# Hybrid trunk: Strassen projections, attention, state-space and convolution branches, residual norm

A Trainium2 kernel in Tile, and a series of changes to it. Each change is traced through the code, then its result is given.

The kernel projects normalised input through large weight matrices, runs attention, state-space and convolution branches, merges them, and adds the result to the input before a final RMS norm. Several large products use a Strassen scheme in which `strassen` accumulates seven products in eight PSUM banks, with every operand split into a high and a low float32r part. Weight pieces are loaded ahead in the fixed order `seq` by `next_piece`, up to `PLA` pieces in advance and never past `state["limit"]`. TensorE multiplies, VectorE and ScalarE split weights and drain the banks, and GpSimd issues many of the DMAs. The pools hand out slots by tag, and the dependencies tracked on the tiles order the engines.

## The inputs

The reference program's inputs, by name, type and shape:

~~~text
x: float32 [1, 512, 2048]
norm_w: float32 [1, 2048]
w_in: float32 [1, 2048, 20496]
diff_lambda: float32 [1, 4, 64]
diff_subln_w: float32 [1, 128]
swa_sinks: float32 [1, 16]
ssd_conv_w: float32 [1, 4, 1536]
ssd_conv_b: float32 [1, 1536]
ssd_dt_bias: float32 [1, 16]
ssd_a_log: float32 [1, 16]
ssd_d: float32 [1, 16]
ssd_norm_w: float32 [1, 1024]
conf_conv_w: float32 [1, 31, 1024]
conf_conv_b: float32 [1, 1024]
conf_ln_w: float32 [1, 1024]
conf_ln_b: float32 [1, 1024]
w_branch: float32 [1, 4, 1024, 2048]
w_out: float32 [1, 2048, 2048]
rel_bias: float32 [32, 24]
final_norm_w: float32 [2048]
~~~

## The kernel

This version passes the check below. Parts that the changes do not touch are left out, as marked.

~~~python
import math
from contextlib import ExitStack
import numpy as np
import concourse.bass as bass
import concourse.tile as tile
from concourse import mybir
from concourse._compat import with_exitstack
from concourse.masks import make_identity, make_upper_triangular
F32 = mybir.dt.float32
F32R = mybir.dt.float32r
AF = mybir.ActivationFunctionType
ALU = mybir.AluOpType
AX = mybir.AxisListType
PSUM = bass.MemoryType.PSUM
DRAM = bass.MemoryType.DRAM
P = 128
S = 512
D = 2048
NT = S // P
KT = D // P
BW = 1024
NB = BW // P
EPS = 1e-6
BIG = -1e30
LAM_INIT = 0.8 - 0.6 * math.exp(-0.3 * 0)
AQ, AK, AV, AG = 0, 1024, 2048, 3072
BQ, BK, BV, BG = 4096, 5120, 5376, 5632
CX, CB, CC = 6656, 7680, 7936
CDT, CZ = 8192, 8208
DV, DGT, DG = 9232, 10256, 11280
MG = 12304
N_IN = MG + 4 * D
KH = KT // 2
NGATE = 4 * D // (2 * S)
NGROUP = NGATE + 1
BRANCHES = (2, 3, 0, 1)
EARLY = (CB, CC, CB + P, CC + P, CX, CX + P)
PLA = 6
TCKW = {"schedule_with_timeline_sim": True}
def rest(st, gi):
    return (1, 2) if gi == 0 else (2, 0, 1) if (st, gi) == ("h", NGROUP - 1) else (0, 1, 2)
def build_sequence():
    seq = []
    def proj(col):
        for half in range(2):
            seq.append(("p", col, half))
# ... lines 47 to 49 left out
    def first_products(st):
        for r in range(2):
            for kp in range(KH // 2):
                seq.append(("s0", st, r, kp))
    def groups(st, n):
        for gi in range(n):
            for k in range(KH):
                seq.append(("s1", st, gi, k))
            for r in rest(st, gi):
                for kp in range(KH // 2):
                    seq.append(("s2", st, gi, r, kp))
# ... lines 61 to 97 left out
def hybrid_trunk(ctx, tc, x, norm_w, w_in, diff_lambda, diff_subln_w, swa_sinks, ssd_conv_w,
# ... lines 99 to 101 left out
    V, A, G, T = nc.vector, nc.scalar, nc.gpsimd, nc.tensor
    pools = {}
    def open_pool(name, bufs=1, side="left", **kw):
        pools[name] = tc.tile_pool(name=name, bufs=bufs, side=side, reuse_waits="tile", **kw)
        return pools[name].__enter__()
    def close_pool(*names):
        for name in names:
            pools.pop(name).__exit__(None, None, None)
    const = ctx.enter_context(tc.tile_pool(name="const", bufs=1, side="left"))
    sp = ctx.enter_context(tc.tile_pool(name="sp", bufs=4, side="left"))
    ps = ctx.enter_context(tc.tile_pool(name="ps", bufs=1, space=PSUM))
    dram = ctx.enter_context(tc.tile_pool(name="dram", bufs=1, space=DRAM))
# ... lines 114 to 117 left out
    def next_phase(name):
        if phase:
            close_pool(phase.pop())
        phase.append(name)
        return open_pool(name)
    def acc_tile():
        return ps.tile([P, S], F32, tag="acc", bufs=3, name="acc")
    def tr_tile():
        return ps.tile([P, S], F32, tag="tr", bufs=2, name="tr")
    def s_tile(m):
        return ps.tile([P, S], F32, tag=f"s{m}", name=f"s{m}")
    def o_tile():
        return ps.tile([P, S], F32, tag="o", name="o")
    def tmp(n=S):
        return tp.tile([P, S], F32, tag="t", name="t")[:, :n]
    def early(n=S):
        return tp.tile([P, 516], F32, tag="ev", name="ev")[:, :n]
    def keep(tag):
        return yp.tile([P, S], F32, tag=tag, name="keep_" + tag)
    def hold(dt=F32):
        return tp.tile([P, S], dt, tag="hd", bufs=6, name="hd")
    def split(src, hi, lo):
        A.copy(hi, src)
        V.tensor_tensor(lo, src, hi.bitcast(F32), op=ALU.subtract)
# ... lines 142 to 144 left out
    ident = const.tile([P, P], F32, name="ident")
    make_identity(nc, ident)
    mhalf = const.tile([P, 8], F32, name="mhalf")
    G.memset(mhalf, -0.5)
    tri = const.tile([P, P], F32, name="tri")
    ones = const.tile([P, P], F32, name="ones")
    rows = tmp(3 * P).rearrange("p (a b) -> p a b", a=3)
    def pow_rstd(dst, src, n, scale):
        u = sp.tile([P, 8], F32, tag="pw", name="pw")
        V.tensor_scalar(u[:, :n], src, scale, EPS, op0=ALU.mult, op1=ALU.add)
        G.tensor_tensor(dst, u[:, :n], mhalf[:, :n], op=ALU.pow)
    def row_of_tokens(cols4):
        pt = tr_tile()
        for t in range(NT):
            T.matmul(pt[:, t * P:(t + 1) * P], lhsT=cols4[:, t:t + 1].to_broadcast([P, P]), rhs=ident,
                     start=True, stop=True)
        return pt
# ... lines 162 to 171 left out
    def columns(st, gi):
        if st == "m":
            return gi * S, gi * S + 2 * S
        if gi == NGATE:
            return AV, AV + S
        c = MG + gi // 2 * D + gi % 2 * S
        return c, c + 2 * S
    def halves_of(sh, *srcs, tag="w"):
        hi = (wp if tag == "w" else mgw).tile(sh, F32R, tag=tag + "h", name="wh")
        lo = (wp if tag == "w" else mgw).tile(sh, F32R, tag=tag + "l", name="wl")
        if len(srcs) == 1:
            A.copy(hi, srcs[0])
            V.tensor_tensor(lo, srcs[0], hi.bitcast(F32), op=ALU.subtract)
        else:
            for j, src in enumerate(srcs):
                A.copy(hi[:, j], src)
            for j, src in enumerate(srcs):
                V.tensor_tensor(lo[:, j], src, hi[:, j].bitcast(F32), op=ALU.subtract)
        return hi, lo
    def strassen_piece(key):
# ... lines 192 to 195 left out
        if key[0] == "s1":
            k = key[3]
            if k % 2 == 0:
                y = mgw.tile(sh, F32, tag="vr", name="vr")
                nc.sync.dma_start(y, wv[:, KH + k:KH + k + 2, n2:n2 + S])
                t2s[st, gi, k // 2] = (mgt.tile(sh, F32, tag="t2", name="t2"), y)
            t2, y = t2s[st, gi, k // 2]
            x = wp.tile(sh, F32, tag="wr", name="wr")
# ... lines 204 to 217 left out
        if key[0] == "s0":
            x = wp.tile(sh, F32, tag="wr", name="wr")
            nc.sync.dma_start(x, wv[:, r * KH + 2 * kp:r * KH + 2 * kp + 2, n1:n1 + S])
            return halves_of(sh, x)
        if r == 1 and gi == 0:
            x = wp.tile(sh, F32, tag="wr", name="wr")
# ... lines 224 to 229 left out
        x = wp.tile(sh, F32, tag="wr", name="wr")
# ... lines 231 to 235 left out
    def make_piece(i):
# ... lines 237 to 248 left out
        raw = wp.tile(sh, F32, tag="wr", name="wr")
        nc.sync.dma_start(raw, src)
        hi = wp.tile(sh, F32R, tag="wh", name="wh")
        lo = wp.tile(sh, F32R, tag="wl", name="wl")
        A.copy(hi, raw)
        V.tensor_tensor(lo, raw, hi.bitcast(F32), op=ALU.subtract)
        pieces[i] = (hi, lo)
    def next_piece(key):
        i = state["used"]
        assert seq[i] == key, (seq[i], key)
        state["used"] += 1
        while state["made"] < min(len(seq), i + PLA + 1, state["limit"]):
            make_piece(state["made"])
            state["made"] += 1
        return pieces.pop(i)
    banks = [acc_tile, acc_tile, acc_tile, lambda: s_tile(0), lambda: s_tile(1), tr_tile, tr_tile, o_tile]
    nwc = const.tile([P, KT], F32, name="nwc")
# ... lines 266 to 268 left out
    hhq = [hp.tile([P, 4, S], F32R, tag="hh", name="hh") for _ in range(4)]
    hlq = [hp.tile([P, 4, S], F32R, tag="hl", name="hl") for _ in range(4)]
    hh = [hhq[k // 4][:, k % 4, :] for k in range(KT)]
    hl = [hlq[k // 4][:, k % 4, :] for k in range(KT)]
    ssq = const.tile([P, NT, 4], F32, name="ssq")
    rst = const.tile([P, NT], F32, name="rst")
    rb = const.tile([P, S], F32, name="rb")
    xv = x[0].rearrange("(t p) c -> p t c", p=P)
    xt = []
    def load_x(q):
        xq = []
        for a in range(2):
            xa = ph.tile([P, 2, S], F32, tag="x", bufs=8, name="xt")
            nc.sync.dma_start(xa, xv[:, 2 * a:2 * a + 2, q * S:(q + 1) * S])
            xq += [xa[:, 0], xa[:, 1]]
        xt.append(xq)
# ... lines 285 to 316 left out
    sst = const.tile([P, NT], F32, name="sst")
# ... lines 318 to 322 left out
    def bcast_row(ap, n, name):
        t = const.tile([P, n], F32, name=name)
        nc.sync.dma_start(t, bass.AP(ap.tensor, ap.offset, [[0, P], [1, n]]))
        return t
    VR = [("cb", ssd_conv_b, 12), ("fb", conf_conv_b, 8), ("lw", conf_ln_w, 8),
# ... lines 328 to 333 left out
    NV = base
# ... lines 335 to 337 left out
    cols = const.tile([P, NV + 248], F32, name="cols")
# ... lines 339 to 345 left out
    def col(nm, i):
        return cols[:, off[nm] + i:off[nm] + i + 1]
    def gemm(acc, keys, xs):
        n = 0
        last = len(keys) * 8 - 1
        for key in keys:
            wh, wl = next_piece(key)
            for k in range(8):
                xh, xl = xs[n]
                T.matmul(acc, lhsT=wh[:, k, :], rhs=xh, start=(n == 0), stop=False)
                T.matmul(acc, lhsT=wh[:, k, :], rhs=xl, start=False, stop=False)
                T.matmul(acc, lhsT=wl[:, k, :], rhs=xh, start=False, stop=(n == last))
                n += 1
    hx = list(zip(hh, hl))
    def proj(c, bank=None):
        acc = bank() if bank else acc_tile()
        gemm(acc, [("p", c, 0), ("p", c, 1)], hx)
        return acc
    gate_d = dram.tile([4, NT, P, D], F32, name="gate_d")
    val_d = dram.tile([NT, P, BW], F32, name="val_d")
    y_d = dram.tile([4, NB, P, S], F32, name="y_d")
    raw_d = dram.tile([len(EARLY), P, S], F32, name="raw_d")
    silu_d = dram.tile([3, NB, P, S], F32, name="silu_d")
    a21_d = dram.tile([2, KH // 2, P, 2, S // 2], F32R, name="a21_d")
    H2 = S // 2
    close_pool(phase.pop(), "tp")
    sab = open_pool("sab")
    mgw = open_pool("mgw", 2, "right")
    mgt = open_pool("mgt", 4, "right")
    mge = open_pool("mge", 3, "right")
    state["limit"] = first_up
    sums, aq = {}, {"h": (hhq, hlq)}
    for n in (1, 2, 3):
        sh, sl = (sab.tile([P, KH, H2], F32R, name=f"s{n}{o}") for o in "hl")
        for kp in range(KH // 2):
            sums["h", n, kp] = sh[:, 2 * kp:2 * kp + 2], sl[:, 2 * kp:2 * kp + 2]
    def put(hi, lo, src):
        A.copy(hi, src)
        V.tensor_tensor(lo, src, hi.bitcast(F32), op=ALU.subtract)
    def whole(dst, hi, lo):
        V.tensor_tensor(dst, hi.bitcast(F32), lo.bitcast(F32), op=ALU.add)
    def make_sums(kp):
        x1, x2 = ev_pair(), ev_pair()
        q, rows2 = kp // 2, slice(kp % 2 * 2, kp % 2 * 2 + 2)
        whole(x1, hhq[q][:, rows2], hlq[q][:, rows2])
        a11, a21, a22, s2 = x1[:, :, :H2], x1[:, :, H2:], x2[:, :, :H2], x2[:, :, H2:]
        whole(a22, hhq[q + 2][:, rows2, H2:], hlq[q + 2][:, rows2, H2:])
        V.tensor_tensor(a22, a21, a22, op=ALU.add)
        V.tensor_tensor(s2, a22, a11, op=ALU.subtract)
        V.tensor_tensor(a21, a11, a21, op=ALU.subtract)
        for n, src in ((2, s2), (3, a21), (1, a22)):
            put(*sums["h", n, kp], src)
    def make_s4(kp):
        x = ev_pair()
        q, rows2 = kp // 2, slice(kp % 2 * 2, kp % 2 * 2 + 2)
        for part, o in ((hhq, 0), (hlq, 1)):
            G.dma_start(a21_d[o, kp], part[q][:, rows2, H2:])
        whole(x[:, :, :H2], hhq[q + 2][:, rows2, :H2], hlq[q + 2][:, rows2, :H2])
        whole(x[:, :, H2:], *sums["h", 2, kp])
        V.tensor_tensor(x[:, :, :H2], x[:, :, :H2], x[:, :, H2:], op=ALU.subtract)
        put(hhq[q][:, rows2, H2:], hlq[q][:, rows2, H2:], x[:, :, :H2])
    def stat(st, n, k, t):
        if n == 4 and st == "h" or n == 3 and st == "m":
            return block(st, k, t, 1)
        c = slice(t * P, (t + 1) * P)
        if st == "m" and n < 3:
            c = slice((n - 1) * H2 + t * P, (n - 1) * H2 + (t + 1) * P)
            return [part[:, c] for part in sums["m", k]]
        return [part[:, k % 2, c] for part in sums[st, n, k // 2]]
    def block(st, k, t, half):
        c = slice(half * H2 + t * P, half * H2 + (t + 1) * P)
        return [part[k // 4][:, k % 4, c] for part in aq[st]]
    def mm3(acc, x, w, first, last):
        T.matmul(acc, lhsT=x[0], rhs=w[0], start=first, stop=False)
        T.matmul(acc, lhsT=x[0], rhs=w[1], start=False, stop=False)
        T.matmul(acc, lhsT=x[1], rhs=w[0], start=False, stop=last)
    def ev_pair():
        return mge.tile([P, 2, S], F32, tag="e", name="e")
    def gate_place(gi, half, right, a, last):
        d = a if a is not None and last else ev_pair()
        return [d[:, 0], d[:, 1]]
    def gate(gi, half, t, right, dst, a, bank, spare):
        tt = half * 2 + t
        src = bank
        if a is not None:
            V.tensor_tensor(dst, a, bank, op=ALU.add)
            src = dst
        if gi == NGATE:
            A.activation(dst, src, AF.Copy, scale=rst[:, tt:tt + 1])
            G.dma_start(val_d[tt][:, right * S:(right + 1) * S], dst)
            return
        n = gi % 2 * S + right * 2 * S
        A.activation(dst, src, AF.Sigmoid, scale=rst[:, tt:tt + 1])
        G.dma_start(gate_d[gi // 2, tt][:, n:n + S], dst)
    def early_proj(i, bank, dst):
        acc = proj(EARLY[i], bank) if bank else first[i]
        V.tensor_tensor(dst, acc, rb, op=ALU.mult)
        G.dma_start(raw_d[i], dst)
    def first_products(st, between):
        u2 = ev_pair()
        ba = [acc_tile(), acc_tile()]
        for r in range(2):
            for kp in range(KH // 2):
                wh, wl = next_piece(("s0", st, r, kp))
                for j in range(2):
                    k = 2 * kp + j
                    for t in range(2):
                        x = block(st, r * KH + k, t, 0)
                        for a, b in ((x[0], wh), (x[0], wl), (x[1], wh)):
                            T.matmul(ba[t], lhsT=a, rhs=b[:, j], start=(r == 0 and k == 0 and a is x[0] and b is wh),
                                     stop=(k == KH - 1 and a is x[1]), skip_group_check=True)
            if r == 0:
                for t in range(2):
                    A.copy(u2[:, t], ba[t])
        between(ba)
        return ba, u2
    def first_of_h(ba):
        make_sums(0)
        u = ev_pair()
        for t in range(2):
            gate(0, 0, t, 0, u[:, t], None, ba[t], None)
        for i in range(2, len(EARLY), 2):
            e = ev_pair()
            early_proj(i, o_tile, e[:, 0])
            early_proj(i + 1, tr_tile, e[:, 1])
            make_sums(i // 2)
        make_sums(3)
    def restore():
        for kp in range(KH // 2):
            for part, o in zip((hhq, hlq), range(2)):
                G.dma_start(part[kp // 2][:, kp % 2 * 2:kp % 2 * 2 + 2, H2:], a21_d[o, kp])
    def strassen(st, gi, place, finish, between, after_sums=None):
        if gi == 0:
            ba, u2 = first_products(st, between)
        else:
            ba = [acc_tile(), acc_tile()]
        bc = [s_tile(0), s_tile(1)]
        bd = [tr_tile(), tr_tile()]
        bb = [acc_tile(), o_tile()]
        for k in range(KH):
            (xh, xl), (yh, yl) = next_piece(("s1", st, gi, k))
            ends = (k == 0, k == KH - 1)
            for bank, x, w in ((ba, lambda t: block(st, k, t, 0), (xh[0], xl[0])),
                               (bc, lambda t: stat(st, 2, k, t), (yh[:, 0], yl[:, 0])),
                               (bd, lambda t: stat(st, 3, k, t), (yh[:, 1], yl[:, 1])),
                               (bb, lambda t: stat(st, 1, k, t), (xh[1], xl[1]))):
                if w[0] is not None:
                    for t in range(2):
                        mm3(bank[t], x(t), w, *ends)
        if after_sums is not None:
            after_sums()
        if gi > 0:
            u2 = ev_pair()
            for t in range(2):
                A.copy(u2[:, t], ba[t])
        u3 = ev_pair()
        for t in range(2):
            V.tensor_tensor(u2[:, t], u2[:, t], bc[t], op=ALU.add)
        for t in range(2):
            V.tensor_tensor(u3[:, t], u2[:, t], bd[t], op=ALU.add)
        d = place(gi, 1, 1, u3, True)
        for t in range(2):
            finish(gi, 1, t, 1, d[t], u3[:, t], bb[t], bc[t])
        for r in rest(st, gi):
            bank, a = (ba, bd, bb)[r], (u2 if r else None)
            d = place(gi, r % 2, r // 2, a, r == rest(st, gi)[-1])
            for kp in range(KH // 2):
                wh, wl = next_piece(("s2", st, gi, r, kp))
                for j in range(2):
                    k = 2 * kp + j
                    for t in range(2):
                        x = stat(st, 4, k, t) if r == 2 else block(st, KH + k, t, r)
                        T.matmul(bank[t], lhsT=x[0], rhs=wh[:, j], start=False, stop=False, skip_group_check=True)
                        T.matmul(bank[t], lhsT=x[0], rhs=wl[:, j], start=False, stop=False, skip_group_check=True)
                        T.matmul(bank[t], lhsT=x[1], rhs=wh[:, j], start=False, stop=(k == KH - 1),
                                 skip_group_check=True)
            if (st, gi, r) == ("h", 0, 1):
                for kp in range(KH // 2):
                    make_s4(kp)
            if (st, gi) == ("h", NGROUP - 1) and r == 2:
                restore()
            for t in range(2):
                finish(gi, r % 2, t, r // 2, d[t], None if a is None else a[:, t], bank[t], bank[t])
    e = ev_pair()
    for i in range(2):
        early_proj(i, None, e[:, i])
    for gi in range(NGROUP):
        strassen("h", gi, gate_place, gate, first_of_h)
    close_pool("mge", "mgt", "mgw", "sab")
    yp = open_pool("yp", NB, "right")
    tp = open_pool("tp", 4, "right")
    ml = open_pool("ml", 2, "right")
    def silu_of(acc, dst):
        sg = early()
        V.tensor_tensor(dst, acc, rb, op=ALU.mult)
        A.activation(sg, dst, AF.Sigmoid)
        V.tensor_tensor(dst, dst, sg, op=ALU.mult)
    alog = bcast_row(ssd_a_log, 16, "alog")
    dtb = bcast_row(ssd_dt_bias, 16, "dtb")
    drow = bcast_row(ssd_d, 16, "drow")
    neg_a = const.tile([P, 16], F32, name="neg_a")
    dcol = const.tile([P, 8], F32, name="dcol")
    dt = const.tile([P, 4, 16], F32, name="dt")
    acum = const.tile([P, 64], F32, name="acum")
    cdec = const.tile([P, 4, 16], F32, name="cdec")
    sdec = const.tile([P, 4, 16], F32, name="sdec")
    acum_d = dram.tile([64, P], F32, name="acum_d")
    def load_dt():
        raw = early(KT * 16).rearrange("p (k c) -> p k c", k=KT)
        nc.sync.dma_start(raw, w_in_v[:, :, CDT:CDT + 16])
        w = ph.tile([P, KT, P], F32R, tag="se", bufs=2, name="dtw")
        A.copy(w[:, :, 0:16], raw)
        V.tensor_tensor(w[:, :, 16:32], raw, w[:, :, 0:16].bitcast(F32), op=ALU.subtract)
        A.copy(w[:, :, 32:P].rearrange("p k (c n) -> p k c n", n=16), raw.unsqueeze(2).to_broadcast([P, KT, 6, 16]))
        return w
    def do_dt(w):
        acc = acc_tile()
        for k in range(KT):
            T.matmul(acc, lhsT=w[:, k, :], rhs=hh[k], start=(k == 0), stop=False)
            T.matmul(acc, lhsT=w[:, k, :], rhs=hl[k], start=False, stop=(k == KT - 1))
        draw = tmp()
        V.tensor_tensor(draw[:32], acc[:32], rb[:32], op=ALU.mult)
        pt = tr_tile()
        for t in range(NT):
            T.transpose(pt[:, t * 32:(t + 1) * 32], draw[:32, t * P:(t + 1) * P], ident[:32, :32])
        ptv = pt[:, :P].rearrange("p (t c) -> p t c", t=NT)
        lo = ph.tile([P, 64], F32, tag="d64", bufs=8, name="d64").rearrange("p (t c) -> p t c", t=NT)
        V.tensor_copy(lo, ptv[:, :, 16:32])
        v = ph.tile([P, 64], F32, tag="d64", bufs=8, name="d64").rearrange("p (t c) -> p t c", t=NT)
        V.tensor_tensor(v, ptv[:, :, 0:16], lo, op=ALU.add)
        V.tensor_tensor(v, v, dtb.unsqueeze(1).to_broadcast([P, NT, 16]), op=ALU.add)
        nabs = ph.tile([P, 64], F32, tag="d64", bufs=8, name="d64").rearrange("p (t c) -> p t c", t=NT)
        V.tensor_scalar(nabs, v, -1.0, None, op0=ALU.mult)
        V.tensor_tensor(nabs, nabs, v, op=ALU.min)
        u = ph.tile([P, 64], F32, tag="d64", bufs=8, name="d64").rearrange("p (t c) -> p t c", t=NT)
        A.activation(u, nabs, AF.Exp)
        den = ph.tile([P, 64], F32, tag="d64", bufs=8, name="d64").rearrange("p (t c) -> p t c", t=NT)
# ... lines 583 to 585 left out
        V.tensor_tensor(s1, u, den, op=ALU.mult)
        s2 = den
        V.tensor_tensor(s2, s1, s1, op=ALU.mult)
        pl = nabs
        V.tensor_scalar(pl, s2, 2.0 / 17, 2.0 / 15, op0=ALU.mult, op1=ALU.add)
# ... lines 591 to 598 left out
        da = ph.tile([P, 64], F32, tag="d64", bufs=8, name="d64").rearrange("p (t c) -> p t c", t=NT)
# ... lines 600 to 615 left out
        for hf in range(2):
            V.tensor_copy(dcol[hf * 64:(hf + 1) * 64, :], dv[hf * 64:(hf + 1) * 64, :, hf])
    def conv4(c0, ch, dst):
        pad = early(S + 3)
        G.memset(pad[:, 0:3], 0.0)
# ... lines 621 to 633 left out
    for g in range(2):
        sz = []
        def gate_z():
            z = keep("yl")
            silu_of(proj(CZ + (g * 4 + len(sz)) * P), z)
            sz.append(z)
# ... lines 640 to 656 left out
        xdt = ph.tile([P, NT, S], F32, tag="xdt", name="xdt")
        xdec = ph.tile([P, NT - 1, S], F32, tag="xdec", name="xdec")
# ... lines 659 to 675 left out
        pa = ml.tile([P, 2, S], F32, tag="ml", name="prev_a")
        pb = ml.tile([P, S], F32, tag="ml", name="prev_b")
# ... lines 678 to 691 left out
        for t in range(NT):
            se = ph.tile([P, 2, 8, P], F32, tag="se", bufs=2, name="se")
# ... lines 694 to 736 left out
        rs = sp.tile([P, 8], F32, tag="rs", name="rs")
# ... lines 738 to 743 left out
    def stored_silu(i, c, w):
        sg = hold()
        silu_of(proj(w + c * P), sg)
        G.dma_start(silu_d[i, c], sg)
# ... lines 748 to 756 left out
    csum = ph.tile([P, S], F32, tag="csum", name="csum")
    taps = []
    def run_taps(n):
        for _ in range(min(n, len(taps))):
            taps.pop(0)()
    def conv_taps(c, pad, y):
        def tap(j):
            w = cols[:, NV + j * 8 + c:NV + j * 8 + c + 1]
            if j == 0:
                V.tensor_scalar(y, pad[:, 0:S], w, col("fb", c), op0=ALU.mult, op1=ALU.add)
            else:
                V.scalar_tensor_tensor(y, pad[:, j:j + S], w, y, op0=ALU.mult, op1=ALU.add)
            if j == 30 and c == 0:
                G.tensor_copy(csum, y)
            elif j == 30:
                G.tensor_tensor(csum, csum, y, op=ALU.add)
        return [lambda j=j: tap(j) for j in range(31)]
    for c in range(NB):
# ... lines 775 to 777 left out
        pad = ph.tile([P, 544], F32, tag="pad", bufs=3, name="pad")[:, :S + 30]
# ... lines 779 to 808 left out
    rs = sp.tile([P, 8], F32, tag="rs", name="rs")
    pow_rstd(rs[:, :4], pt[:, :4], 4, 1.0 / BW)
    rd = row_of_tokens(rs)
    rbs = ph.tile([P, S], F32, tag="rbs", name="rbs")
# ... lines 813 to 815 left out
    for c in range(NB):
        sg = hold()
        G.dma_start(sg, silu_d[0, c])
        u = ph.tile([P, S], F32, tag="u", bufs=4, name="u")
        V.tensor_tensor(u, cv[c], rbs, op=ALU.mult)
        s2 = ph.tile([P, S], F32, tag="s2", bufs=4, name="s2")
# ... lines 822 to 827 left out
    rel = const.tile([P, 24], F32, name="rel")
    nc.sync.dma_start(rel[:32], rel_bias)
    nc.sync.dma_start(rel[32:34], ext)
    vec_d = dram.tile([24, 640], F32, name="vec_d")
# ... lines 832 to 840 left out
    def reversed_blocks(ap):
        (ps_, pn), (st, _) = ap.ap
        return bass.AP(ap.tensor, ap.offset + st * (P - 1), [[ps_, pn], [st * P, NT], [-st, P]])
    def blocks(ap):
        return ap.rearrange("p (t r) -> p t r", t=NT)
    def halves(m):
        return slice(m * 64, (m + 1) * 64), slice((1 - m) * 64, (2 - m) * 64)
    def queries(acc, at):
        qs = []
        for m in range(2):
# ... lines 851 to 855 left out
            t = ph.tile([P, S], F32R, tag="qs", bufs=4, name="qs")
# ... lines 857 to 860 left out
    def keys(k, kk, kl):
        for m in range(2):
            own, other = halves(m)
            A.copy(kk[m][own], k[own])
            G.tensor_scalar(kk[m][other], k[own], 1.0, None, op0=ALU.mult)
            V.tensor_tensor(kl[m][own], k[own], kk[m][own].bitcast(F32), op=ALU.subtract)
            A.copy(kl[m][other], kl[m][own].bitcast(F32))
    def scores(dst, qs, i, kk, kl, k0, n):
        q = qs[:, i * P:(i + 1) * P]
        T.matmul(dst[:, :n], lhsT=q, rhs=kk[:, k0:k0 + n], start=True, stop=False)
        T.matmul(dst[:, :n], lhsT=q, rhs=kl[:, k0:k0 + n], start=False, stop=True)
    def toeplitz(dst, head, start, n):
        G.dma_start(dst, bass.AP(vec_d.tensor, vec_d.offset + head * 640 + start, [[1, P], [1, n]]))
    dl = tmp(256)
# ... lines 875 to 878 left out
    l2 = const.tile([P, 2], F32, name="l2")
    V.tensor_reduce(l2, lp, axis=AX.X, op=ALU.add)
    A.activation(l2, l2, AF.Exp)
    nlam = const.tile([P, 1], F32, name="nlam")
    V.tensor_tensor(nlam, l2[:, 1:2], l2[:, 0:1], op=ALU.subtract)
    V.tensor_scalar(nlam, nlam, -LAM_INIT, None, op0=ALU.add)
    slw = const.tile([P, 1], F32, name="slw")
    V.tensor_scalar(slw, col("sl", 0), 1.0 - LAM_INIT, None, op0=ALU.mult)
    for h in range(8):
        tb = ph.tile([P, S], F32, tag="tb", bufs=2, name="tb")
# ... lines 889 to 898 left out
        ss = sp.tile([P, 8], F32, tag="ss", name="ss")
        for i in range(NT):
            n = (i + 1) * P
            mx = sp.tile([P, 2], F32, tag="mx", name="mx")
            sm = sp.tile([P, 2], F32, tag="sm", name="sm")
            pr = ph.tile([P, 2, S], F32, tag="pp", bufs=3, name="pr")[:, :, :n]
# ... lines 905 to 919 left out
            aT = ph.tile([P, S], F32, tag="aT", bufs=3, name="aT")
# ... lines 921 to 928 left out
        rs = sp.tile([P, 8], F32, tag="rs", name="rs")
# ... lines 930 to 940 left out
    for j in range(2):
        kk, kl = [yp.tile([P, S], F32R, tag="yh", name="kk") for _ in range(2)], [hold(F32R), hold(F32R)]
# ... lines 943 to 955 left out
    for j in range(8):
        tb = ph.tile([P, S], F32, tag="tb", bufs=2, name="tb")
# ... lines 958 to 969 left out
        for n in range(NT):
# ... lines 971 to 973 left out
            mx = sp.tile([P, 2], F32, tag="mx", name="mx")
            sm = sp.tile([P, 2], F32, tag="sm", name="sm")
            es = sp.tile([P, 2], F32, tag="es", name="es")
            p = ph.tile([P, S], F32, tag="pb", bufs=4, name="pb")
# ... lines 978 to 1000 left out
            pT = ph.tile([P, S], F32, tag="aT", bufs=4, name="pT")
            A.copy(pT[:, :2 * nk], pt[:, :2 * nk])
            for m in range(2):
                for b in range(nb):
# ... lines 1005 to 1011 left out
        G.dma_start(y_d[1, j], y)
    close_pool(phase.pop(), "ml", "tp", "yp", "hp")
    yq = [None] * 4
    yq[0], yq[2] = open_pool("y0", 2), open_pool("y2", 2)
    mx = open_pool("mx", 2)
    mp = open_pool("mp", 24)
    yq[1], yq[3] = open_pool("y1", 2), open_pool("y3", 2)
    gp = open_pool("gp", 2, "right")
    up = open_pool("up", 2, "right")
    sets = [[acc_tile, acc_tile, acc_tile, lambda: s_tile(0)], [lambda: s_tile(1), tr_tile, tr_tile, o_tile]]
    def load_y(bi):
        his = [yq[bi % 2].tile([P, 4, S], F32R, tag="y", name="yh") for _ in range(2)]
        los = [yq[2 + bi % 2].tile([P, 4, S], F32R, tag="y", name="yl") for _ in range(2)]
        for kp in range(NB // 2):
            raw = wp.tile([P, 2, S], F32, tag="wr", name="wr")
            nc.sync.dma_start(raw, y_d[BRANCHES[bi], 2 * kp:2 * kp + 2].rearrange("k p s -> p k s"))
            r = kp % 2 * 2
            split(raw, his[kp // 2][:, r:r + 2], los[kp // 2][:, r:r + 2])
        return his, los
    merged = {}
    mqh, mql = [None] * 4, [None] * 4
    aq["m"] = mqh, mql
    def turn(nb, hi, lo, srcs):
        pt = sets[nb % 2][turned[0] % 4]()
        turned[0] += 1
        for i, src in enumerate(srcs):
            T.transpose(pt[:, i * P:(i + 1) * P], src, ident)
        put(hi, lo, pt)
    turned = [0]
    def merged_blocks(nb):
        mqh[nb] = (mx if nb > 1 else yq[0]).tile([P, 4, S], F32R, tag="mh" if nb > 1 else "y", name="mh")
        mql[nb] = (mx if nb > 1 else yq[2]).tile([P, 4, S], F32R, tag="ml" if nb > 1 else "y", name="ml")
        def part(m, c):
            return m[:, c * P:(c + 1) * P]
        own = [merged[t, nb] for t in range(NT)]
        if nb < 2:
            s3 = []
            for t in range(2):
                u = up.tile([P, S], F32, tag="u", name="u")
                V.tensor_tensor(u, own[t], own[2 + t], op=ALU.subtract)
                s3.append(u)
        for c in range(4):
            turn(nb, mqh[nb][:, c], mql[nb][:, c], [part(m, c) for m in (own[:2] + s3 if nb < 2 else own)])
        if nb < 2:
            return
        left = [merged[t, nb - 2] for t in range(NT)]
        for t in range(2):
            V.tensor_tensor(left[2 + t], left[2 + t], own[2 + t], op=ALU.add)
            V.tensor_tensor(left[t], left[2 + t], left[t], op=ALU.subtract)
        for c in range(4):
            pair = [mp.tile([P, S], F32R, tag="m", name="sm") for _ in range(2)]
            sums["m", (nb - 2) * 4 + c] = pair
            turn(nb, *pair, [part(left[i], c) for i in (2, 3, 0, 1)])
        for t in range(2):
            V.tensor_tensor(own[t], own[t], left[t], op=ALU.subtract)
        for c in (0, 2):
            pair = [mp.tile([P, 2, S // 2], F32R, tag="m", name="sm") for _ in range(2)]
            sums["m", 4, (nb - 2) * 2 + c // 2] = pair
            turn(nb, *(o.rearrange("p j t -> p (j t)") for o in pair), [part(own[t], c + j) for j in range(2) for t in range(2)])
    ys = load_y(0)
    state["limit"] = first_m
    for bi, br in enumerate(BRANCHES):
        for nb in range(4):
            gt = gp.tile([P, NT, S], F32, tag="g", name="gt")
            G.dma_start(gt, gate_d[br, :, :, nb * S:(nb + 1) * S].rearrange("t p n -> p t n"))
            if nb == 1 and bi < 3:
                ys_next = load_y(bi + 1)
            accs = [bank() for bank in sets[nb % 2]]
            for k2 in range(NB // 2):
                wh, wl = next_piece(("u", br, nb, k2))
                for j in range(2):
                    k = 2 * k2 + j
                    for t in range(NT):
                        c = slice(t * P, (t + 1) * P)
                        mm3(accs[t], (ys[0][k // 4][:, k % 4, c], ys[1][k // 4][:, k % 4, c]),
                            (wh[:, j], wl[:, j]), k == 0, k == NB - 1)
            for t in range(NT):
                if bi == 0:
                    merged[t, nb] = mp.tile([P, S], F32, tag="m", name="m")
                    V.tensor_tensor(merged[t, nb], accs[t], gt[:, t], op=ALU.mult)
                else:
                    u = up.tile([P, S], F32, tag="u", name="u")
# ... lines 1094 to 1097 left out
        if bi < 3:
            ys = ys_next
    close_pool("up", "gp", "y3", "y1")
    mge = open_pool("mge", 3, "right")
    mgt = open_pool("mgt", 4, "right")
    mgw = open_pool("mgw", 2, "right")
    state["limit"] = len(seq)
    fs = const.tile([P, NT, 4], F32, name="fs")
    res_d = dram.tile([2, 2, P, 2, S], F32, name="res_d")
    xb = x[0].rearrange("(h t p) (e n) -> h e p t n", h=2, t=2, n=S)
    ob = out[0].rearrange("(t p) (e n) -> t e p n", p=P, n=S)
    fw, res = [], {}
    def row_tiles():
        return [mp.tile([P, S], F32, tag="m", name="r") for _ in range(2)]
    def res_place(gi, half, right, a, last):
        if gi == 0:
            e = ev_pair()
            G.dma_start(e, xb[half, 2 * right])
            r = [e[:, 0], e[:, 1]]
        else:
            r = res[half, 1 + 2 * right] = row_tiles()
            for t in range(2):
                G.dma_start(r[t], xb[half, 1 + 2 * right][:, t])
        if a is not None:
            for t in range(2):
                V.tensor_tensor(r[t], r[t], a[:, t], op=ALU.add)
        return r
    def finish_rows(half):
        for t in range(2):
            tt = half * 2 + t
            fq = sp.tile([P, 1], F32, tag="fq", name="fq")
            fr = sp.tile([P, 1], F32, tag="fr", name="fr")
            V.tensor_reduce(fq, fs[:, tt, :], axis=AX.X, op=ALU.add)
            pow_rstd(fr, fq, 1, 1.0 / D)
            for eb in (0, 2, 1, 3):
                r = res[half, eb][t]
                if (half, eb) == (0, 3):
                    V.scalar_tensor_tensor(r, r, fr, fw[eb], op0=ALU.mult, op1=ALU.mult)
                elif eb % 2:
                    A.activation(r, r, AF.Copy, scale=fr)
                else:
                    V.tensor_scalar(r, r, fr, None, op0=ALU.mult)
                (nc.sync if eb % 2 else nc.scalar).dma_start(ob[tt, eb], r)
    def residual(gi, half, t, right, dst, a, bank, spare):
        eb = gi + 2 * right
        V.tensor_tensor(dst, dst, bank, op=ALU.add)
        A.activation(spare, dst, AF.Square, accum_out=fs[:, half * 2 + t, eb:eb + 1])
        if gi == 0:
            G.dma_start(res_d[half, right][:, t], dst)
            return
        if (half, right) != (0, 1):
            G.tensor_tensor(dst, dst, fw[eb], op=ALU.mult)
        if t == 1 and (half, right) in ((1, 0), (0, 1)):
            finish_rows(half)
    def load_rest():
        close_pool("mgw")
        fin = open_pool("fin", 4, "right")
        for eb in range(4):
            f = fin.tile([P, S], F32, tag="f", name="fw")
            G.dma_start(f, bass.AP(final_norm_w.tensor, final_norm_w.offset + eb * S, [[0, P], [1, S]]))
            fw.append(f)
        for half in (1, 0):
            for right in range(2):
                r = res[half, 2 * right] = row_tiles()
                for t in range(2):
                    G.dma_start(r[t], res_d[half, right][:, t])
                    G.tensor_tensor(r[t], r[t], fw[2 * right], op=ALU.mult)
    def first_of_m(ba):
        d = res_place(0, 0, 0, None, False)
        for t in range(2):
            residual(0, 0, t, 0, d[t], None, ba[t], ba[t])
    strassen("m", 0, res_place, residual, first_of_m)
    strassen("m", 1, res_place, residual, None, load_rest)
    close_pool("fin", "mgt", "mge", "mp", "mx", "y2", "y0", "wp")
_INS = ["x", "norm_w", "w_in", "diff_lambda", "diff_subln_w", "swa_sinks", "ssd_conv_w", "ssd_conv_b",
        "ssd_dt_bias", "ssd_a_log", "ssd_d", "ssd_norm_w", "conf_conv_w", "conf_conv_b", "conf_ln_w",
        "conf_ln_b", "w_branch", "w_out", "rel_bias", "final_norm_w"]
_OUTS = [((1, 512, 2048), "float32")]
# ... lines 1176 to 1194 left out
def kernel(**inputs):
    import concourse.bacc as _bacc
    from concourse.bass_utils import run_bass_kernel_spmd as _run
    nc = _bacc.Bacc("TRN2", target_bir_lowering=False, num_devices=1)
    arrays, args = {}, []
    given = {n: np.ascontiguousarray(inputs[n]) for n in _INS}
    given.update(shape_constants())
    for name, a in given.items():
        arrays[f"in_{name}_dram"] = a
        args.append(nc.dram_tensor(f"in_{name}_dram", a.shape, mybir.dt.from_np(a.dtype), kind="ExternalInput").ap())
    for i, (shape, dtype) in enumerate(_OUTS):
        dt = mybir.dt.from_np(np.dtype(dtype))
        args.append(nc.dram_tensor(f"out_{i}_dram", shape, dt, kind="ExternalOutput").ap())
# ... lines 1208 to 1212 left out
~~~

## The check

Each version is built for the chip and then run in the instruction-level simulator with its race detector on. The run must end, and the outputs must be finite and agree with the reference within bounds. A version can fail by a data race (a PSUM bank conflict among them), a semaphore race, a deadlock, NaN or inf, wrong values, a read of memory that it has not written, or a refusal by the build. The simulator fills memory that was never written with NaN and refuses most reads of bytes that still belong to an earlier tile. Tile gives a tile its slot at its first write; tiles of one tag take their slots in the order in which the code first writes them, while other ready work may be reordered; a deadlock over slots is found when the kernel is built.

## Change 1, to the kernel above

~~~diff
--- before.py
+++ after.py
@@ -482,6 +482,9 @@
         bc = [s_tile(0), s_tile(1)]
         bd = [tr_tile(), tr_tile()]
         bb = [acc_tile(), o_tile()]
+        limit = state["limit"]
+        if gi == 0:
+            state["limit"] = seq.index(("s2", st, 0, 1, 0)) + 2
         for k in range(KH):
             (xh, xl), (yh, yl) = next_piece(("s1", st, gi, k))
             ends = (k == 0, k == KH - 1)
@@ -506,19 +509,20 @@
         d = place(gi, 1, 1, u3, True)
         for t in range(2):
             finish(gi, 1, t, 1, d[t], u3[:, t], bb[t], bc[t])
+        state["limit"] = limit
         for r in rest(st, gi):
             bank, a = (ba, bd, bb)[r], (u2 if r else None)
             d = place(gi, r % 2, r // 2, a, r == rest(st, gi)[-1])
-            for kp in range(KH // 2):
-                wh, wl = next_piece(("s2", st, gi, r, kp))
-                for j in range(2):
-                    k = 2 * kp + j
-                    for t in range(2):
-                        x = stat(st, 4, k, t) if r == 2 else block(st, KH + k, t, r)
-                        T.matmul(bank[t], lhsT=x[0], rhs=wh[:, j], start=False, stop=False, skip_group_check=True)
-                        T.matmul(bank[t], lhsT=x[0], rhs=wl[:, j], start=False, stop=False, skip_group_check=True)
-                        T.matmul(bank[t], lhsT=x[1], rhs=wh[:, j], start=False, stop=(k == KH - 1),
-                                 skip_group_check=True)
+            split_rows = (st, gi, r) == ("m", 1, 2)
+            for kps in ([0], [1], [2, 3]) if split_rows else ([kp] for kp in range(KH // 2)):
+                w = [next_piece(("s2", st, gi, r, kp)) for kp in kps]
+                steps = [(i, j, t) for i in range(len(kps)) for j in range(2) for t in range(2)]
+                for i, j, t in sorted(steps, key=lambda a: a[2]) if len(kps) > 1 else steps:
+                    k, (wh, wl) = 2 * kps[i] + j, w[i]
+                    x = stat(st, 4, k, t) if r == 2 else block(st, KH + k, t, r)
+                    T.matmul(bank[t], lhsT=x[0], rhs=wh[:, j], start=False, stop=False, skip_group_check=True)
+                    T.matmul(bank[t], lhsT=x[0], rhs=wl[:, j], start=False, stop=False, skip_group_check=True)
+                    T.matmul(bank[t], lhsT=x[1], rhs=wh[:, j], start=False, stop=(k == KH - 1), skip_group_check=True)
             if (st, gi, r) == ("h", 0, 1):
                 for kp in range(KH // 2):
                     make_s4(kp)
@@ -1106,7 +1110,8 @@
     res_d = dram.tile([2, 2, P, 2, S], F32, name="res_d")
     xb = x[0].rearrange("(h t p) (e n) -> h e p t n", h=2, t=2, n=S)
     ob = out[0].rearrange("(t p) (e n) -> t e p n", p=P, n=S)
-    fw, res = [], {}
+    ls = const.tile([P, NT], F32, name="ls")
+    fw, res, parts = [], {}, {}
     def row_tiles():
         return [mp.tile([P, S], F32, tag="m", name="r") for _ in range(2)]
     def res_place(gi, half, right, a, last):
@@ -1122,33 +1127,44 @@
             for t in range(2):
                 V.tensor_tensor(r[t], r[t], a[:, t], op=ALU.add)
         return r
-    def finish_rows(half):
+    def other_sums(half):
+        last = 1 if half else 3
         for t in range(2):
-            tt = half * 2 + t
-            fq = sp.tile([P, 1], F32, tag="fq", name="fq")
-            fr = sp.tile([P, 1], F32, tag="fr", name="fr")
-            V.tensor_reduce(fq, fs[:, tt, :], axis=AX.X, op=ALU.add)
-            pow_rstd(fr, fq, 1, 1.0 / D)
-            for eb in (0, 2, 1, 3):
-                r = res[half, eb][t]
-                if (half, eb) == (0, 3):
-                    V.scalar_tensor_tensor(r, r, fr, fw[eb], op0=ALU.mult, op1=ALU.mult)
-                elif eb % 2:
-                    A.activation(r, r, AF.Copy, scale=fr)
-                else:
-                    V.tensor_scalar(r, r, fr, None, op0=ALU.mult)
-                (nc.sync if eb % 2 else nc.scalar).dma_start(ob[tt, eb], r)
+            part = sp.tile([P, 1], F32, tag="fq", name="fq")
+            rows_fs = fs[:, half * 2 + t, :]
+            V.memset(rows_fs[:, last:last + 1], D * EPS)
+            V.tensor_reduce(part, rows_fs, axis=AX.X, op=ALU.add)
+            parts[half, t] = part
+    def finish_row(half, t):
+        last = 1 if half else 3
+        fr = sp.tile([P, 1], F32, tag="fr", name="fr")
+        V.tensor_scalar(fr, ls[:, half * 2 + t:half * 2 + t + 1], parts[half, t], 1.0 / D, op0=ALU.add, op1=ALU.mult)
+        G.tensor_tensor(fr, fr, mhalf[:, :1], op=ALU.pow)
+        for eb in (last, 0, 2, 4 - last):
+            r = res[half, eb][t]
+            if eb == last or half == 1:
+                V.scalar_tensor_tensor(r, r, fr, fw[eb], op0=ALU.mult, op1=ALU.mult)
+            elif eb == 2:
+                V.tensor_scalar(r, r, fr, None, op0=ALU.mult)
+            else:
+                A.activation(r, r, AF.Copy, scale=fr)
+            (nc.sync if eb % 2 else nc.scalar).dma_start(ob[half * 2 + t, eb], r)
     def residual(gi, half, t, right, dst, a, bank, spare):
         eb = gi + 2 * right
+        tt = half * 2 + t
+        final = gi == 1 and (half, right) in ((1, 0), (0, 1))
+        if final and t == 0:
+            other_sums(half)
         V.tensor_tensor(dst, dst, bank, op=ALU.add)
-        A.activation(spare, dst, AF.Square, accum_out=fs[:, half * 2 + t, eb:eb + 1])
+        A.activation(spare, dst, AF.Square, accum_out=ls[:, tt:tt + 1] if final else fs[:, tt, eb:eb + 1])
         if gi == 0:
             G.dma_start(res_d[half, right][:, t], dst)
-            return
-        if (half, right) != (0, 1):
-            G.tensor_tensor(dst, dst, fw[eb], op=ALU.mult)
-        if t == 1 and (half, right) in ((1, 0), (0, 1)):
-            finish_rows(half)
+        if final:
+            finish_row(half, t)
+        if (gi, half, right, t) == (1, 1, 0, 1):
+            for e in (0, 2, 1):
+                for r in res[0, e]:
+                    V.tensor_tensor(r, r, fw[e], op=ALU.mult)
     def load_rest():
         close_pool("mgw")
         fin = open_pool("fin", 4, "right")
~~~

The change caps piece prefetch in the first group, runs the last two pieces of the final product row by row, and splits `finish_rows` into `other_sums` and `finish_row`, moving where `fw` is applied. Two things are to be checked: whether `state["limit"]` still lets `next_piece` make every piece it pops, and whether each `res` tile is multiplied by `fw` exactly once across `load_rest`, `residual` and `finish_row`.

For `gi == 0` the cap is `seq.index(("s2", st, 0, 1, 0)) + 2`. `rest(st, 0)` is `(1, 2)`, so `groups` appends the eight `("s1", st, 0, k)` keys just before that key, and every index `i` popped in the `s1` loop lies below the cap. `next_piece` makes piece `i` before `pieces.pop(i)`, and `state["limit"] = limit` restores the bound before any `s2` key is popped.

`load_rest` still runs `G.tensor_tensor(r[t], r[t], fw[2 * right], op=ALU.mult)` on `res[half, 0]` and `res[half, 2]` of both halves. For `half == 1`, `finish_row` takes the `scalar_tensor_tensor` branch for all four blocks, so blocks 0 and 2 are multiplied by `fw[eb]` again. For `half == 0`, the new loop `for e in (0, 2, 1):` in `residual` multiplies blocks 0 and 2 again before `finish_row(0, t)`.

Blocks 1 and 3 are multiplied once. Blocks 0 and 2, columns 0 to 511 and 1024 to 1535 of every row, are stored with `fw` applied twice, so the output holds wrong values.

Verdict: it gives wrong values.

Result: the version gave wrong values.

~~~text
output 0 (1, 512, 2048): relative error 5.313e+00 (under 2e-2 is asked for); farthest at (0, 232, 1498): -380.1142272949219 for -39.41903305053711
~~~

## Change 2, to the kernel above

~~~diff
--- before.py
+++ after.py
@@ -509,16 +509,16 @@
         for r in rest(st, gi):
             bank, a = (ba, bd, bb)[r], (u2 if r else None)
             d = place(gi, r % 2, r // 2, a, r == rest(st, gi)[-1])
-            for kp in range(KH // 2):
-                wh, wl = next_piece(("s2", st, gi, r, kp))
-                for j in range(2):
-                    k = 2 * kp + j
-                    for t in range(2):
-                        x = stat(st, 4, k, t) if r == 2 else block(st, KH + k, t, r)
-                        T.matmul(bank[t], lhsT=x[0], rhs=wh[:, j], start=False, stop=False, skip_group_check=True)
-                        T.matmul(bank[t], lhsT=x[0], rhs=wl[:, j], start=False, stop=False, skip_group_check=True)
-                        T.matmul(bank[t], lhsT=x[1], rhs=wh[:, j], start=False, stop=(k == KH - 1),
-                                 skip_group_check=True)
+            split_rows = (st, gi, r) == ("m", 1, 2)
+            for kps in ([0], [1], [2, 3]) if split_rows else ([kp] for kp in range(KH // 2)):
+                w = [next_piece(("s2", st, gi, r, kp)) for kp in kps]
+                steps = [(i, j, t) for i in range(len(kps)) for j in range(2) for t in range(2)]
+                for i, j, t in sorted(steps, key=lambda a: a[2]) if len(kps) > 1 else steps:
+                    k, (wh, wl) = 2 * kps[i] + j, w[i]
+                    x = stat(st, 4, k, t) if r == 2 else block(st, KH + k, t, r)
+                    T.matmul(bank[t], lhsT=x[0], rhs=wh[:, j], start=False, stop=False, skip_group_check=True)
+                    T.matmul(bank[t], lhsT=x[0], rhs=wl[:, j], start=False, stop=False, skip_group_check=True)
+                    T.matmul(bank[t], lhsT=x[1], rhs=wh[:, j], start=False, stop=(k == KH - 1), skip_group_check=True)
             if (st, gi, r) == ("h", 0, 1):
                 for kp in range(KH // 2):
                     make_s4(kp)
~~~

The change regroups the loop over the second products so that, for the last product of the final group, two weight pieces are fetched together and the matmuls run one row tile at a time. Two things are to be checked: whether the slots of `wh` and `wl` can hold both pieces until their last matmul, and whether each `bank[t]` still receives every `k` once with `stop` on its last matmul.

`rest("m", 1)` is `(0, 1, 2)`, so `kps == [2, 3]` names the last two pieces of the last group. With `PLA = 6`, piece `kp` 3 was made when `r == 1`, `kp` 1 was popped, six keys earlier. The paired calls of `next_piece` thus leave the code order of the first writes of `wh` and `wl` unchanged. Of the weight tiles, the 12 matmuls of `kp` 2 read only its own, and they write `bank[0]` and `bank[1]`; none needs `kp` 3. The six with `t` 1 stand after the first six of `kp` 3 in the code, but ready work may be reordered. A slot wait of `kp` 3 therefore hangs only on work that never waits for it, and no circle forms.

The sort by `a[2]` is stable, so each `t` meets `k` 4, 5, 6, 7 after 0 to 3. Each bank receives 8 times 3 matmuls in its former order, and `stop=(k == KH - 1)` is true only on the last. All have `start=False`; the Trainium skill's PSUM page says that such matmuls add where the written bits are set, and the `s1` loop set them. Elsewhere `kps` has one entry and `steps` repeats the old order.

Verdict: it passes the check.

Result: the version passed the check.

## Change 3, to the kernel above

~~~diff
--- before.py
+++ after.py
@@ -408,9 +408,6 @@
         if n == 4 and st == "h" or n == 3 and st == "m":
             return block(st, k, t, 1)
         c = slice(t * P, (t + 1) * P)
-        if st == "m" and n < 3:
-            c = slice((n - 1) * H2 + t * P, (n - 1) * H2 + (t + 1) * P)
-            return [part[:, c] for part in sums["m", k]]
         return [part[:, k % 2, c] for part in sums[st, n, k // 2]]
     def block(st, k, t, half):
         c = slice(half * H2 + t * P, half * H2 + (t + 1) * P)
@@ -422,8 +419,7 @@
     def ev_pair():
         return mge.tile([P, 2, S], F32, tag="e", name="e")
     def gate_place(gi, half, right, a, last):
-        d = a if a is not None and last else ev_pair()
-        return [d[:, 0], d[:, 1]]
+        return a if a is not None and last else ev_pair()
     def gate(gi, half, t, right, dst, a, bank, spare):
         tt = half * 2 + t
         src = bank
@@ -505,7 +501,7 @@
             V.tensor_tensor(u3[:, t], u2[:, t], bd[t], op=ALU.add)
         d = place(gi, 1, 1, u3, True)
         for t in range(2):
-            finish(gi, 1, t, 1, d[t], u3[:, t], bb[t], bc[t])
+            finish(gi, 1, t, 1, d[:, t], u3[:, t], bb[t], bc[t])
         for r in rest(st, gi):
             bank, a = (ba, bd, bb)[r], (u2 if r else None)
             d = place(gi, r % 2, r // 2, a, r == rest(st, gi)[-1])
@@ -525,7 +521,7 @@
             if (st, gi) == ("h", NGROUP - 1) and r == 2:
                 restore()
             for t in range(2):
-                finish(gi, r % 2, t, r // 2, d[t], None if a is None else a[:, t], bank[t], bank[t])
+                finish(gi, r % 2, t, r // 2, d[:, t], None if a is None else a[:, t], bank[t], bank[t])
     e = ev_pair()
     for i in range(2):
         early_proj(i, None, e[:, i])
@@ -1059,9 +1055,16 @@
             V.tensor_tensor(left[2 + t], left[2 + t], own[2 + t], op=ALU.add)
             V.tensor_tensor(left[t], left[2 + t], left[t], op=ALU.subtract)
         for c in range(4):
-            pair = [mp.tile([P, S], F32R, tag="m", name="sm") for _ in range(2)]
-            sums["m", (nb - 2) * 4 + c] = pair
-            turn(nb, *pair, [part(left[i], c) for i in (2, 3, 0, 1)])
+            k = (nb - 2) * 4 + c
+            if c % 2 == 0:
+                pair = [[mp.tile([P, 2, S // 2], F32R, tag="m", name="sm") for _ in range(2)] for _ in range(2)]
+                sums["m", 1, k // 2], sums["m", 2, k // 2] = pair
+            pt = sets[nb % 2][turned[0] % 4]()
+            turned[0] += 1
+            for i in range(4):
+                T.transpose(pt[:, i * P:(i + 1) * P], part(left[(i + 2) % 4], c), ident)
+            for n in range(2):
+                put(*(o[:, c % 2] for o in pair[n]), pt[:, n * H2:(n + 1) * H2])
         for t in range(2):
             V.tensor_tensor(own[t], own[t], left[t], op=ALU.subtract)
         for c in (0, 2):
@@ -1106,21 +1109,13 @@
     res_d = dram.tile([2, 2, P, 2, S], F32, name="res_d")
     xb = x[0].rearrange("(h t p) (e n) -> h e p t n", h=2, t=2, n=S)
     ob = out[0].rearrange("(t p) (e n) -> t e p n", p=P, n=S)
-    fw, res = [], {}
-    def row_tiles():
-        return [mp.tile([P, S], F32, tag="m", name="r") for _ in range(2)]
+    fin, fw, res = {}, [], {}
     def res_place(gi, half, right, a, last):
-        if gi == 0:
-            e = ev_pair()
-            G.dma_start(e, xb[half, 2 * right])
-            r = [e[:, 0], e[:, 1]]
-        else:
-            r = res[half, 1 + 2 * right] = row_tiles()
-            for t in range(2):
-                G.dma_start(r[t], xb[half, 1 + 2 * right][:, t])
+        r = fin["p"].tile([P, 2, S], F32, tag="r", bufs=8, name="r") if gi else ev_pair()
+        G.dma_start(r, xb[half, gi + 2 * right])
         if a is not None:
             for t in range(2):
-                V.tensor_tensor(r[t], r[t], a[:, t], op=ALU.add)
+                V.tensor_tensor(r[:, t], r[:, t], a[:, t], op=ALU.add)
         return r
     def finish_rows(half):
         for t in range(2):
@@ -1130,7 +1125,7 @@
             V.tensor_reduce(fq, fs[:, tt, :], axis=AX.X, op=ALU.add)
             pow_rstd(fr, fq, 1, 1.0 / D)
             for eb in (0, 2, 1, 3):
-                r = res[half, eb][t]
+                r = res[half, eb][:, t]
                 if (half, eb) == (0, 3):
                     V.scalar_tensor_tensor(r, r, fr, fw[eb], op0=ALU.mult, op1=ALU.mult)
                 elif eb % 2:
@@ -1147,28 +1142,37 @@
             return
         if (half, right) != (0, 1):
             G.tensor_tensor(dst, dst, fw[eb], op=ALU.mult)
-        if t == 1 and (half, right) in ((1, 0), (0, 1)):
-            finish_rows(half)
+        if t == 1:
+            res[half, eb] = dst_pair[half, right]
+            if right == 0 and half == 1:
+                finish_rows(1)
+            elif right == 1 and half == 0:
+                finish_rows(0)
+    dst_pair = {}
+    def last_place(gi, half, right, a, last):
+        dst_pair[half, right] = res_place(gi, half, right, a, last)
+        return dst_pair[half, right]
     def load_rest():
-        close_pool("mgw")
-        fin = open_pool("fin", 4, "right")
+        close_pool("mgw", "mp")
+        fin["p"] = open_pool("fin")
         for eb in range(4):
-            f = fin.tile([P, S], F32, tag="f", name="fw")
+            f = fin["p"].tile([P, S], F32, tag="f", bufs=4, name="fw")
             G.dma_start(f, bass.AP(final_norm_w.tensor, final_norm_w.offset + eb * S, [[0, P], [1, S]]))
             fw.append(f)
         for half in (1, 0):
             for right in range(2):
-                r = res[half, 2 * right] = row_tiles()
+                r = fin["p"].tile([P, 2, S], F32, tag="r", bufs=8, name="r")
+                G.dma_start(r, res_d[half, right])
                 for t in range(2):
-                    G.dma_start(r[t], res_d[half, right][:, t])
-                    G.tensor_tensor(r[t], r[t], fw[2 * right], op=ALU.mult)
+                    G.tensor_tensor(r[:, t], r[:, t], fw[2 * right], op=ALU.mult)
+                res[half, 2 * right] = r
     def first_of_m(ba):
         d = res_place(0, 0, 0, None, False)
         for t in range(2):
-            residual(0, 0, t, 0, d[t], None, ba[t], ba[t])
+            residual(0, 0, t, 0, d[:, t], None, ba[t], ba[t])
     strassen("m", 0, res_place, residual, first_of_m)
-    strassen("m", 1, res_place, residual, None, load_rest)
-    close_pool("fin", "mgt", "mge", "mp", "mx", "y2", "y0", "wp")
+    strassen("m", 1, last_place, residual, None, load_rest)
+    close_pool("fin", "mx", "y2", "y0", "mgt", "mge", "wp")
 _INS = ["x", "norm_w", "w_in", "diff_lambda", "diff_subln_w", "swa_sinks", "ssd_conv_w", "ssd_conv_b",
         "ssd_dt_bias", "ssd_a_log", "ssd_d", "ssd_norm_w", "conf_conv_w", "conf_conv_b", "conf_ln_w",
         "conf_ln_b", "w_branch", "w_out", "rel_bias", "final_norm_w"]
~~~

The change repacks the merged stage's `sums` by pairs of `k`, turns the residual rows into paired tiles, and moves them to a pool `fin` opened after `mp` is closed in `load_rest`. Two things are to be checked: whether `stat` finds each block of `sums` where `merged_blocks` put it, and whether every tile of `mp` has had its last read, in code order, when `load_rest` closes `mp`.

`merged_blocks` puts `left[2]`, `left[3]` in the first `H2` columns of `pt` and `left[0]`, `left[1]` in the rest, and `put` sends them to `sums` 1 and 2 at `[:, c % 2]`. As `c % 2 == k % 2`, `stat` finds each block.

`load_rest` closes `mp` after the `s1` loop, yet the `r == 2` matmuls later read `sums["m", 4, k // 2]`, eight tiles of `mp`. `fin` opens over the same bytes: with tags laid out in code order, after four `f`, the first five `r` lie over `mp` slots 4 to 13. With slots handed out in order, `merged[t, nb]` took slot `4 * nb + t`. For `nb == 3`, 18 sums, `left` and `own[:2]` fill 24 slots, so the last six sums, four of them number 4, inherit slots 4 to 7, 12 and 13.

Tag `r` is first written in code order, and its fifth tile is `d` of `place(gi, 1, 1, u3, True)`. So `finish(gi, 1, t, 1,` cannot read `bb[t]` before the `r == 2` matmuls free those sums, while these matmuls write `bb[t]` and wait for that read. Their pieces keep their `wh` slots, the next `A.copy(hi, srcs[0])` waits for one, and the build deadlocks.

Verdict: it deadlocks.

Result: the version deadlocked.

~~~text
DeadlockException: Deadlock detected!
Tile wh_18593 (needed by I-18595, InstTensorCopy from kernel.py::183) is waiting for a slot of tag 'wh' (without tag= or offset=, a tile's tag is its name) of pool 'wp' (bufs=3); all of that tag's slots are held by wh_18529, wh_18547, wh_18575.
If the tiles on a line above must be live at the same time, raise bufs= for their tag or give some of them another tag.
  line 1212, in kernel: with tile.TileContext(nc, **TCKW) as tc:
~~~

## Change 4, on top of change 2

~~~diff
--- before.py
+++ after.py
@@ -482,6 +482,9 @@
         bc = [s_tile(0), s_tile(1)]
         bd = [tr_tile(), tr_tile()]
         bb = [acc_tile(), o_tile()]
+        limit = state["limit"]
+        if gi == 0:
+            state["limit"] = seq.index(("s2", st, 0, 1, 0)) + 2
         for k in range(KH):
             (xh, xl), (yh, yl) = next_piece(("s1", st, gi, k))
             ends = (k == 0, k == KH - 1)
@@ -506,6 +509,7 @@
         d = place(gi, 1, 1, u3, True)
         for t in range(2):
             finish(gi, 1, t, 1, d[t], u3[:, t], bb[t], bc[t])
+        state["limit"] = limit
         for r in rest(st, gi):
             bank, a = (ba, bd, bb)[r], (u2 if r else None)
             d = place(gi, r % 2, r // 2, a, r == rest(st, gi)[-1])
@@ -1106,7 +1110,8 @@
     res_d = dram.tile([2, 2, P, 2, S], F32, name="res_d")
     xb = x[0].rearrange("(h t p) (e n) -> h e p t n", h=2, t=2, n=S)
     ob = out[0].rearrange("(t p) (e n) -> t e p n", p=P, n=S)
-    fw, res = [], {}
+    ls = const.tile([P, NT], F32, name="ls")
+    fw, res, parts = [], {}, {}
     def row_tiles():
         return [mp.tile([P, S], F32, tag="m", name="r") for _ in range(2)]
     def res_place(gi, half, right, a, last):
@@ -1161,7 +1166,6 @@
                 r = res[half, 2 * right] = row_tiles()
                 for t in range(2):
                     G.dma_start(r[t], res_d[half, right][:, t])
-                    G.tensor_tensor(r[t], r[t], fw[2 * right], op=ALU.mult)
     def first_of_m(ba):
         d = res_place(0, 0, 0, None, False)
         for t in range(2):
~~~

The change caps piece prefetch during the first group, declares `ls` and `parts`, and drops the multiplication by `fw` from `load_rest`. Two things are to be checked: whether each block of `res` has been multiplied by its `fw` exactly once when `finish_rows` stores it, and whether the temporary `state["limit"]` still lets `next_piece` make every piece that the `s1` loop pops.

Blocks are numbered `eb = gi + 2 * right`. At `gi == 1`, `residual` runs `G.tensor_tensor(dst, dst, fw[eb], op=ALU.mult)` on block 1 of both halves and on block 3 of half 1. Block 3 of half 0 is skipped there and gets `fw[eb]` from the `scalar_tensor_tensor` in `finish_rows`. Blocks 0 and 2 belong to `gi == 0`, where `residual` returns after the store to `res_d`. They come back through `load_rest`, which for them now only issues `G.dma_start(r[t], res_d[half, right][:, t])`. For them `finish_rows` runs `V.tensor_scalar(r, r, fr, None, op0=ALU.mult)`, which applies `fr` alone. Columns 0 to 511 and 1024 to 1535 of every row are therefore stored without `fw`.

The cap is `seq.index(("s2", st, 0, 1, 0)) + 2`, and the eight `s1` keys of group 0 stand just before that key. Each index popped in the `s1` loop is below the cap, and `state["limit"] = limit` lifts it before the `s2` loop. All pieces are made; the missing weight leaves two of the four column blocks wrong.

Verdict: it gives wrong values.

Result: the version gave wrong values.

~~~text
output 0 (1, 512, 2048): relative error 6.217e-01 (under 2e-2 is asked for); farthest at (0, 26, 128): 4.6087236404418945 for 41.81963348388672
~~~

## Change 5, on top of change 2

~~~diff
--- before.py
+++ after.py
@@ -482,6 +482,9 @@
         bc = [s_tile(0), s_tile(1)]
         bd = [tr_tile(), tr_tile()]
         bb = [acc_tile(), o_tile()]
+        limit = state["limit"]
+        if gi == 0:
+            state["limit"] = seq.index(("s2", st, 0, 1, 0)) + 2
         for k in range(KH):
             (xh, xl), (yh, yl) = next_piece(("s1", st, gi, k))
             ends = (k == 0, k == KH - 1)
@@ -506,6 +509,7 @@
         d = place(gi, 1, 1, u3, True)
         for t in range(2):
             finish(gi, 1, t, 1, d[t], u3[:, t], bb[t], bc[t])
+        state["limit"] = limit
         for r in rest(st, gi):
             bank, a = (ba, bd, bb)[r], (u2 if r else None)
             d = place(gi, r % 2, r // 2, a, r == rest(st, gi)[-1])
@@ -1106,56 +1110,75 @@
     res_d = dram.tile([2, 2, P, 2, S], F32, name="res_d")
     xb = x[0].rearrange("(h t p) (e n) -> h e p t n", h=2, t=2, n=S)
     ob = out[0].rearrange("(t p) (e n) -> t e p n", p=P, n=S)
-    fw, res = [], {}
+    ls = const.tile([P, NT], F32, name="ls")
+    fw, res, parts, fins = [], {}, {}, []
     def row_tiles():
         return [mp.tile([P, S], F32, tag="m", name="r") for _ in range(2)]
     def res_place(gi, half, right, a, last):
         if gi == 0:
-            e = ev_pair()
-            G.dma_start(e, xb[half, 2 * right])
-            r = [e[:, 0], e[:, 1]]
-        else:
-            r = res[half, 1 + 2 * right] = row_tiles()
-            for t in range(2):
-                G.dma_start(r[t], xb[half, 1 + 2 * right][:, t])
+            e = a if a is not None and last else ev_pair()
+            return [e[:, 0], e[:, 1]]
+        r = res[half, 1 + 2 * right] = row_tiles()
+        for t in range(2):
+            G.dma_start(r[t], xb[half, 1 + 2 * right][:, t])
         if a is not None:
             for t in range(2):
                 V.tensor_tensor(r[t], r[t], a[:, t], op=ALU.add)
         return r
-    def finish_rows(half):
+    def other_sums(half):
+        last = 1 if half else 3
         for t in range(2):
-            tt = half * 2 + t
-            fq = sp.tile([P, 1], F32, tag="fq", name="fq")
-            fr = sp.tile([P, 1], F32, tag="fr", name="fr")
-            V.tensor_reduce(fq, fs[:, tt, :], axis=AX.X, op=ALU.add)
-            pow_rstd(fr, fq, 1, 1.0 / D)
-            for eb in (0, 2, 1, 3):
-                r = res[half, eb][t]
-                if (half, eb) == (0, 3):
-                    V.scalar_tensor_tensor(r, r, fr, fw[eb], op0=ALU.mult, op1=ALU.mult)
-                elif eb % 2:
-                    A.activation(r, r, AF.Copy, scale=fr)
-                else:
-                    V.tensor_scalar(r, r, fr, None, op0=ALU.mult)
-                (nc.sync if eb % 2 else nc.scalar).dma_start(ob[tt, eb], r)
+            part = sp.tile([P, 1], F32, tag="fq", name="fq")
+            rows_fs = fs[:, half * 2 + t, :]
+            V.memset(rows_fs[:, last:last + 1], D * EPS)
+            V.tensor_reduce(part, rows_fs, axis=AX.X, op=ALU.add)
+            parts[half, t] = part
+    def finish_row(half, t):
+        last = 1 if half else 3
+        fr = sp.tile([P, 1], F32, tag="fr", name="fr")
+        V.tensor_scalar(fr, ls[:, half * 2 + t:half * 2 + t + 1], parts[half, t], 1.0 / D, op0=ALU.add, op1=ALU.mult)
+        G.tensor_tensor(fr, fr, mhalf[:, :1], op=ALU.pow)
+        for eb in (last, 0, 2, 4 - last):
+            r = res[half, eb][t]
+            if eb == last or half == 1:
+                V.scalar_tensor_tensor(r, r, fr, fw[eb], op0=ALU.mult, op1=ALU.mult)
+            elif eb == 2:
+                V.tensor_scalar(r, r, fr, None, op0=ALU.mult)
+            else:
+                A.activation(r, r, AF.Copy, scale=fr)
+            (nc.sync if eb % 2 else nc.scalar).dma_start(ob[half * 2 + t, eb], r)
     def residual(gi, half, t, right, dst, a, bank, spare):
         eb = gi + 2 * right
-        V.tensor_tensor(dst, dst, bank, op=ALU.add)
-        A.activation(spare, dst, AF.Square, accum_out=fs[:, half * 2 + t, eb:eb + 1])
+        tt = half * 2 + t
         if gi == 0:
+            if a is None:
+                A.copy(dst, bank)
+            else:
+                V.tensor_tensor(dst, a, bank, op=ALU.add)
             G.dma_start(res_d[half, right][:, t], dst)
             return
-        if (half, right) != (0, 1):
-            G.tensor_tensor(dst, dst, fw[eb], op=ALU.mult)
-        if t == 1 and (half, right) in ((1, 0), (0, 1)):
-            finish_rows(half)
-    def load_rest():
+        final = gi == 1 and (half, right) in ((1, 0), (0, 1))
+        if final and t == 0:
+            other_sums(half)
+        V.tensor_tensor(dst, dst, bank, op=ALU.add)
+        A.activation(spare, dst, AF.Square, accum_out=ls[:, tt:tt + 1] if final else fs[:, tt, eb:eb + 1])
+        if (half, right, t) == (0, 0, 1):
+            load_rest()
+        if final:
+            finish_row(half, t)
+        if (gi, half, right, t) == (1, 1, 0, 1):
+            for e in (0, 2, 1):
+                for r in res[0, e]:
+                    V.tensor_tensor(r, r, fw[e], op=ALU.mult)
+    def load_weights():
         close_pool("mgw")
         fin = open_pool("fin", 4, "right")
+        fins.append(fin)
         for eb in range(4):
             f = fin.tile([P, S], F32, tag="f", name="fw")
             G.dma_start(f, bass.AP(final_norm_w.tensor, final_norm_w.offset + eb * S, [[0, P], [1, S]]))
             fw.append(f)
+    def load_rest():
         for half in (1, 0):
             for right in range(2):
                 r = res[half, 2 * right] = row_tiles()
@@ -1167,7 +1190,7 @@
         for t in range(2):
             residual(0, 0, t, 0, d[t], None, ba[t], ba[t])
     strassen("m", 0, res_place, residual, first_of_m)
-    strassen("m", 1, res_place, residual, None, load_rest)
+    strassen("m", 1, res_place, residual, None, load_weights)
     close_pool("fin", "mgt", "mge", "mp", "mx", "y2", "y0", "wp")
 _INS = ["x", "norm_w", "w_in", "diff_lambda", "diff_subln_w", "swa_sinks", "ssd_conv_w", "ssd_conv_b",
         "ssd_dt_bias", "ssd_a_log", "ssd_d", "ssd_norm_w", "conf_conv_w", "conf_conv_b", "conf_ln_w",
~~~

The change caps early prefetch, stores the first merged group's products in `res_d` without the input or squares, moves the `res_d` loads later, and finishes rows through `other_sums` and `finish_row`. Two things are to be checked: whether every `fs` column that `other_sums` reduces has been written, and whether each `res` tile holds product plus `xb`, scaled by `fw` exactly once, when stored.

In `residual`, the `gi == 0` branch now runs `A.copy(dst, bank)` or `V.tensor_tensor(dst, a, bank, op=ALU.add)`, stores to `res_d` and returns ahead of the `AF.Square` activation. Columns 0 and 2 of `fs` lose their only writer, since `load_rest` just loads and multiplies. At `gi == 1` the final blocks write `ls`, so the activation fills `fs` column 3 for half 1 and column 1 for half 0. `other_sums(1)` is called at `r == 1`, `t == 0`. Its `V.memset` fills column 1, column 3 was written by the earlier `finish(gi, 1, t, 1,` call, and `V.tensor_reduce(part, rows_fs, axis=AX.X, op=ALU.add)` reads all four columns. Two of them were never written, so the reduce reads uninitialised memory.

For `res`, nothing adds `xb` to blocks 0 and 2: `res_place` returns before the load at `gi == 0`, and `load_rest` fetches only the product. Those blocks also meet `fw` twice, in `load_rest` and again in `finish_row` or in the loop over `res[0, e]`. These faults spoil only output values, which are compared after the run, whereas the reduce is refused during it.

Verdict: it reads memory that it has not written, or goes out of bounds.

Result: the version read memory that it had not written, or went out of bounds.

~~~text
RuntimeError: Attempt to read data for sbuf tensor fs_17474 (id: 2468) accessed memory that's partially uninitialized
~~~
